# Two-layer trunk: conformer convolution, stick-breaking attention, convolution-gated FFN, gated embedding

A Trainium2 kernel in Tile, and a series of changes to it. Each change is traced through the code, then its result is given.

Layer 0 runs the conformer convolution and its FFN inside the stack `l0`; the attention phase and layer 1 follow in stacks of their own. Each product with a weight matrix is three float32r matmuls on a high part and a remainder of both operands, accumulated in PSUM and taken out by ScalarE or VectorE, with GpSimd helping on SBUF data. In the convolution phase the eight gated activations `hb` fill the 8 slots of tag `res`, and each half of the sequence runs `depthwise`, `conv_ln` and `pw2`, the last of which takes `res` slots again for the residual rows. Attention replaces the log-space cumulative sum by a reversed running product of sigmoids and passes its output through `o_dram`. Tile places all semaphores, and the tags' slot counts decide how far one stage may run ahead of another.

## The reference

~~~python
import math
import jax, jax.numpy as jnp
from jax import lax
import numpy as np
D_MODEL = 1024
BATCH = 1
SEQ = 1024
DEPTH = 2
N_A = DEPTH // 2
N_B = DEPTH - N_A
N_HEADS = 16
HEAD_DIM = D_MODEL // N_HEADS
CONV_W = 31
FFN_DIM = 2816
FFN_CONV_W = 3
PLE_DIM = 256
Q_BLOCK = 128
LN_EPS = 1e-5
DN_ALPHA = (2.0 * DEPTH) ** 0.25
DN_BETA = (8.0 * DEPTH) ** -0.25
kernel_name = "yoco_conformer_stickbreaking_hybrid"
def layer_norm(x, g, b):
    xf = x.astype(jnp.float32)
    mu = jnp.mean(xf, axis=-1, keepdims=True)
    var = jnp.mean(jnp.square(xf - mu), axis=-1, keepdims=True)
    y = (xf - mu) * lax.rsqrt(var + LN_EPS)
    return (y * g.astype(jnp.float32) + b.astype(jnp.float32)).astype(x.dtype)
def causal_dwconv(x, w, b):
    k = w.shape[0]
    y = lax.conv_general_dilated(
        x, w[:, None, :].astype(x.dtype), window_strides=(1,), padding=[(k - 1, 0)],
        dimension_numbers=("NWC", "WIO", "NWC"), feature_group_count=x.shape[-1])
    return y + b
def conformer_conv(x, pw1_w, pw1_b, dw_w, dw_b, ln_g, ln_b, pw2_w, pw2_b):
    h = x @ pw1_w + pw1_b
    a, g = jnp.split(h, 2, axis=-1)
    h = a * jax.nn.sigmoid(g)
    h = causal_dwconv(h, dw_w, dw_b)
    h = layer_norm(h, ln_g, ln_b)
    h = jax.nn.silu(h)
    return h @ pw2_w + pw2_b
def stick_breaking_attention(q, k, v):
    b, s, h, dh = q.shape
    nb = s // Q_BLOCK
    scale = 1.0 / math.sqrt(dh)
    kh = jnp.transpose(k, (0, 2, 1, 3))
    vh = jnp.transpose(v, (0, 2, 1, 3))
    qb = jnp.transpose(q.reshape(b, nb, Q_BLOCK, h, dh), (1, 0, 3, 2, 4))
    t0s = jnp.arange(nb, dtype=jnp.int32) * Q_BLOCK
    ts = jnp.arange(s, dtype=jnp.int32)
    def block(args):
        qblk, t0 = args
        z = jnp.einsum('bhqd,bhkd->bhqk', qblk, kh).astype(jnp.float32) * scale
        tq = t0 + jnp.arange(Q_BLOCK, dtype=jnp.int32)
        mask = ts[None, :] < tq[:, None]
        log_1m = jnp.where(mask, jax.nn.log_sigmoid(-z), 0.0)
        rev = lax.cumsum(log_1m, axis=3, reverse=True)
        log_a = jax.nn.log_sigmoid(z) + (rev - log_1m)
        a = jnp.where(mask, jnp.exp(log_a), 0.0)
        return jnp.einsum('bhqk,bhkd->bhqd', a.astype(vh.dtype), vh)
    out = lax.map(block, (qb, t0s))
    return jnp.transpose(out, (1, 0, 3, 2, 4)).reshape(b, s, h * dh)
def conv_gated_ffn(x, w_up, w_gate, conv_w, conv_b, w_down):
    u = x @ w_up
    g = causal_dwconv(x @ w_gate, conv_w, conv_b)
    return (jax.nn.silu(g) * u) @ w_down
def setup_inputs(seed: int = 0) -> dict:
    key = jax.random.key(seed)
    ks = jax.random.split(key, 32)
    D, F = D_MODEL, FFN_DIM
    def nrm(k, shape, scale):
        return jax.random.normal(k, shape, jnp.float32) * scale
    return {
        "x": nrm(ks[0], (BATCH, SEQ, D), 1.0),
        "p": nrm(ks[1], (DEPTH, BATCH, SEQ, PLE_DIM), 1.0),
        "a_pw1_w": nrm(ks[2], (N_A, D, 2 * D), D ** -0.5),
        "a_pw1_b": nrm(ks[3], (N_A, 2 * D), 0.02),
        "a_dw_w": nrm(ks[4], (N_A, CONV_W, D), CONV_W ** -0.5),
        "a_dw_b": nrm(ks[5], (N_A, D), 0.02),
        "a_ln_g": 1.0 + nrm(ks[6], (N_A, D), 0.02),
        "a_ln_b": nrm(ks[7], (N_A, D), 0.02),
        "a_pw2_w": nrm(ks[8], (N_A, D, D), D ** -0.5 * DN_BETA),
        "a_pw2_b": nrm(ks[9], (N_A, D), 0.02),
        "b_wq": nrm(ks[10], (N_B, D, D), D ** -0.5),
        "kv_wk": nrm(ks[11], (D, D), D ** -0.5),
        "kv_wv": nrm(ks[12], (D, D), D ** -0.5 * DN_BETA),
        "b_wo": nrm(ks[13], (N_B, D, D), D ** -0.5 * DN_BETA),
        "ln_mix_g": 1.0 + nrm(ks[14], (DEPTH, D), 0.02),
        "ln_mix_b": nrm(ks[15], (DEPTH, D), 0.02),
        "ffn_w_up": nrm(ks[16], (DEPTH, D, F), D ** -0.5),
        "ffn_w_gate": nrm(ks[17], (DEPTH, D, F), D ** -0.5),
        "ffn_conv_w": nrm(ks[18], (DEPTH, FFN_CONV_W, F), FFN_CONV_W ** -0.5),
        "ffn_conv_b": nrm(ks[19], (DEPTH, F), 0.02),
        "ffn_w_down": nrm(ks[20], (DEPTH, F, D), F ** -0.5 * DN_BETA),
        "ple_w_gate": nrm(ks[21], (DEPTH, D, D), D ** -0.5),
        "ple_w_proj": nrm(ks[22], (DEPTH, PLE_DIM, D), PLE_DIM ** -0.5 * DN_BETA),
        "ln_ffn_g": 1.0 + nrm(ks[23], (DEPTH, D), 0.02),
        "ln_ffn_b": nrm(ks[24], (DEPTH, D), 0.02),
    }
def reference(x, p, a_pw1_w, a_pw1_b, a_dw_w, a_dw_b, a_ln_g, a_ln_b, a_pw2_w, a_pw2_b,
              b_wq, kv_wk, kv_wv, b_wo, ln_mix_g, ln_mix_b,
              ffn_w_up, ffn_w_gate, ffn_conv_w, ffn_conv_b, ffn_w_down,
              ple_w_gate, ple_w_proj, ln_ffn_g, ln_ffn_b):
    b, s, d = x.shape
    k_shared = None
    v_shared = None
    for i in range(DEPTH):
        if i < N_A:
            mix = conformer_conv(x, a_pw1_w[i], a_pw1_b[i], a_dw_w[i], a_dw_b[i],
                                 a_ln_g[i], a_ln_b[i], a_pw2_w[i], a_pw2_b[i])
        else:
            j = i - N_A
            if k_shared is None:
                k_shared = (x @ kv_wk).reshape(b, s, N_HEADS, HEAD_DIM)
                v_shared = (x @ kv_wv).reshape(b, s, N_HEADS, HEAD_DIM)
            q = (x @ b_wq[j]).reshape(b, s, N_HEADS, HEAD_DIM)
            mix = stick_breaking_attention(q, k_shared, v_shared) @ b_wo[j]
        x = layer_norm(DN_ALPHA * x + mix, ln_mix_g[i], ln_mix_b[i])
        ffn = conv_gated_ffn(x, ffn_w_up[i], ffn_w_gate[i], ffn_conv_w[i], ffn_conv_b[i], ffn_w_down[i])
        ple = jax.nn.sigmoid(x @ ple_w_gate[i]) * (p[i] @ ple_w_proj[i])
        x = layer_norm(DN_ALPHA * x + ffn + ple, ln_ffn_g[i], ln_ffn_b[i])
    return x
_drawn_inputs = setup_inputs
def setup_inputs(seed=0):
    import zlib
    import numpy as np
    out = dict(_drawn_inputs(seed))
    spreads = {}
    factors = {'a_pw1_b': 8.0,
     'a_dw_b': 6.757,
     'a_ln_g': 62.629,
     'a_ln_b': 66.828,
     'a_pw2_b': 23.549,
     'ffn_conv_b': 8.0}
    for name, (base, spread) in spreads.items():
        noise = np.random.default_rng([zlib.crc32(name.encode()), seed]).standard_normal(out[name].shape)
        drawn = base * np.exp(spread * noise) if base else spread * noise
        out[name] = __import__('jax').numpy.asarray(drawn.astype(out[name].dtype))
    for name, factor in factors.items():
        out[name] = (out[name] * factor).astype(out[name].dtype)
    return out
~~~

## The kernel

This version passes the check below.

~~~python
from contextlib import ExitStack
import concourse.bass as bass
import concourse.tile as tile
from concourse import mybir
from concourse._compat import with_exitstack
from concourse.masks import make_identity
F32 = mybir.dt.float32
F32R = mybir.dt.float32r
I32 = mybir.dt.int32
BF16 = mybir.dt.bfloat16
AF = mybir.ActivationFunctionType
ALU = mybir.AluOpType
PSUM = bass.MemoryType.PSUM
DRAM = bass.MemoryType.DRAM
P = 128
D = 1024
S = 1024
KT = 8
HALF = 512
H = 16
DH = 64
CONV_W = 31
PAD = CONV_W - 1
F = 2816
FT = F // P
PLE = 256
EPS = 1e-5
ALPHA = (2.0 * 2) ** 0.25
NEG = -1.0e30
@with_exitstack
def trunk_kernel(ctx: ExitStack, tc, x, p, a_pw1_w, a_pw1_b, a_dw_w, a_dw_b, a_ln_g, a_ln_b, a_pw2_w, a_pw2_b,
                 b_wq, kv_wk, kv_wv, b_wo, ln_mix_g, ln_mix_b, ffn_w_up, ffn_w_gate, ffn_conv_w, ffn_conv_b,
                 ffn_w_down, ple_w_gate, ple_w_proj, ln_ffn_g, ln_ffn_b, out, stop=None):
    nc = tc.nc
    x2d = x[0]
    out2d = out[0]
    def pool(name, bufs=1, stack=ctx, **kw):
        return stack.enter_context(tc.tile_pool(name=name, bufs=bufs, reuse_waits="tile", **kw))
    const = pool("const")
    xtp = pool("xtp", 4)
    rawp = pool("rawp", 3)
    dram = pool("dram", 1, space=DRAM)
    def sub_l(eng, l, full, h):
        eng.tensor_tensor(out=l, in0=full, in1=h.bitcast(F32), op=ALU.subtract)
    def f32v(ap):
        return ap.bitcast(F32)
    ident = const.tile([P, P], F32, name="ident")
    make_identity(nc, ident)
    identb = const.tile([P, P], BF16, name="identb")
    nc.vector.tensor_copy(out=identb, in_=ident)
    maskb = const.tile([P, P], BF16, name="maskb")
    nc.gpsimd.memset(maskb, 0.0)
    nc.gpsimd.affine_select(out=maskb, in_=maskb, pattern=[[-1, P]], compare_op=ALU.is_gt, fill=NEG,
                            base=0, channel_multiplier=1)
    zero = const.tile([P, 1], F32, name="zero")
    nc.gpsimd.memset(zero, 0.0)
    vec_a = const.tile([P, P], F32, name="vec_a")
    vec_b = const.tile([P, 88], F32, name="vec_b")
    dwc = const.tile([P, KT, CONV_W], F32, name="dwc")
    def w_slab(src, kts, cols):
        return src.rearrange("(k p) n -> p k n", p=P)[:, kts, cols]
    class Weights:
        def __init__(self, wp):
            self.wp = wp
        def load(self, src, shape):
            a, b = shape
            n = a * b
            raw = rawp.tile([P, 1024], F32, name="raw")
            rv = raw[:, 0:n].rearrange("p (a b) -> p a b", a=a)
            nc.sync.dma_start(out=rv, in_=src)
            h = self.wp.tile([P, 1024], F32R, name="wh")
            l = self.wp.tile([P, 1024], F32R, name="wl")
            nc.scalar.copy(out=h[:, 0:n], in_=raw[:, 0:n])
            sub_l(nc.gpsimd, l[:, 0:n], raw[:, 0:n], h[:, 0:n])
            return (h[:, 0:n].rearrange("p (a b) -> p a b", a=a),
                    l[:, 0:n].rearrange("p (a b) -> p a b", a=a))
    def mm3(o, sh, sl, mh, ml, first, last):
        nc.tensor.matmul(out=o, lhsT=sh, rhs=mh, start=first, stop=False)
        nc.tensor.matmul(out=o, lhsT=sh, rhs=ml, start=False, stop=False)
        nc.tensor.matmul(out=o, lhsT=sl, rhs=mh, start=False, stop=last)
    def new_xT():
        return [[xtp.tile([P, KT, HALF], F32R, name="xT") for _ in range(2)] for _ in range(2)]
    def to_T(psp, src, xT, t):
        half, tt = divmod(t, 4)
        ps = psp.tile([P, 1024], F32, name="big")
        for k in range(KT):
            nc.tensor.transpose(out=ps[:, k * P:(k + 1) * P], in_=src[:, k * P:(k + 1) * P], identity=ident)
        pv = ps.rearrange("p (k t) -> p k t", k=KT)
        h, l = (xT[half][i][:, :, tt * P:(tt + 1) * P] for i in range(2))
        nc.scalar.copy(out=h, in_=pv)
        sub_l(nc.vector, l, pv, h)
    def bcast(pl, vec):
        t = pl.tile([P, 1024], F32, name="gb")
        nc.sync.dma_start(out=t, in_=vec.rearrange("(o n) -> o n", o=1).broadcast_to([P, 1024]))
        return t
    def ln_stats(pl, src):
        st = pl.tile([P, 2, 6], F32, name="st")
        for i in range(2):
            nc.vector.bn_stats(out=st[:, i, :], in_=src[:, i * HALF:(i + 1) * HALF])
        mv = pl.tile([P, 2], F32, name="mv")
        nc.vector.bn_aggr(out=mv, in_=st)
        ve = pl.tile([P, 1], F32, name="ve")
        nc.vector.tensor_scalar(out=ve, in0=mv[:, 1:2], scalar1=EPS, scalar2=None, op0=ALU.add)
        rstd = pl.tile([P, 1], F32, name="rstd")
        tmp = pl.tile([P, 1], F32, name="nt")
        nc.vector.tensor_scalar(out=tmp.bitcast(I32), in0=ve.bitcast(I32), scalar1=1, scalar2=None,
                                op0=ALU.logical_shift_right)
        nc.vector.tensor_scalar(out=rstd.bitcast(I32), in0=tmp.bitcast(I32), scalar1=-1.0, scalar2=float(0x5f3759df),
                                op0=ALU.mult, op1=ALU.add)
        for _ in range(3):
            nc.vector.scalar_tensor_tensor(out=tmp, in0=rstd, scalar=ve, in1=rstd, op0=ALU.mult, op1=ALU.mult)
            nc.vector.tensor_scalar(out=tmp, in0=tmp, scalar1=-0.5, scalar2=1.5, op0=ALU.mult, op1=ALU.add)
            nc.vector.tensor_tensor(out=rstd, in0=rstd, in1=tmp, op=ALU.mult)
        return mv, rstd
    def layer_norm(pl, src, dst, g, b):
        mv, rstd = ln_stats(pl, src)
        nc.vector.scalar_tensor_tensor(out=dst, in0=src, scalar=mv[:, 0:1], in1=g, op0=ALU.subtract, op1=ALU.mult)
        nc.vector.scalar_tensor_tensor(out=dst, in0=dst, scalar=rstd, in1=b, op0=ALU.mult, op1=ALU.add)
    def ffn_phase(i, xT, res, g, b, sb, wts, psp, finish):
        small = sb
        bias = vec_a if i == 0 else vec_b
        off = 40 if i == 0 else 0
        def cw(f, j):
            return bias[:, off + j * FT + f:off + j * FT + f + 1]
        def cb(f):
            return bias[:, off + 66 + f:off + 66 + f + 1]
        pT = [[sb.tile([P, S], F32R, name=nm, bufs=4) for _ in range(2)] for nm in ("hid_h", "hid_l")]
        for t2 in range(4):
            raw = rawp.tile([P, 1024], F32, name="raw")
            rv = raw[:, 0:512].rearrange("p (t e) -> p t e", t=2)
            nc.sync.dma_start(out=rv, in_=p[i, 0, t2 * 256:(t2 + 1) * 256, :].rearrange("(t p) e -> p t e", p=P))
            ps = psp.tile([P, HALF], F32, name="sm")
            for j in range(2):
                for t in range(2):
                    nc.tensor.transpose(out=ps[:, j * 256 + t * P:j * 256 + (t + 1) * P],
                                        in_=rv[:, t, j * P:(j + 1) * P], identity=ident)
            for j in range(2):
                h, l = (pT[q][j][:, t2 * 256:(t2 + 1) * 256] for q in range(2))
                nc.scalar.copy(out=h, in_=ps[:, j * 256:(j + 1) * 256])
                sub_l(nc.vector, l, ps[:, j * 256:(j + 1) * 256], h)
        def ple_tile(q, t, wg, wj):
            half, tt = divmod(t, 4)
            ts = slice(tt * P, (tt + 1) * P)
            ps = psp.tile([P, HALF], F32, name="sm")
            xh, xl = xT[half]
            for k in range(KT):
                wh, wl = wg[k // 4]
                mm3(ps[:, 0:256], xh[:, k, ts], xl[:, k, ts], wh[:, k % 4, :], wl[:, k % 4, :], k == 0, k == KT - 1)
            wh, wl = wj
            for k in range(2):
                mm3(ps[:, 256:512], pT[0][k][:, t * P:(t + 1) * P], pT[1][k][:, t * P:(t + 1) * P],
                    wh[:, k, :], wl[:, k, :], k == 0, k == 1)
            sg = sb.tile([P, 256], F32, name="sg", bufs=2)
            nc.scalar.activation(out=sg, in_=ps[:, 0:256], func=AF.Sigmoid)
            nc.vector.tensor_tensor(out=sg, in0=ps[:, 256:512], in1=sg, op=ALU.mult)
            rv = res[t][:, q * 256:(q + 1) * 256]
            nc.vector.scalar_tensor_tensor(out=rv, in0=rv, scalar=ALPHA, in1=sg, op0=ALU.mult, op1=ALU.add)
        for halves, qs in (((0, 1), (0, 1)), ((1, 0), (2, 3))):
            ws = {}
            for half in halves:
                for q in qs:
                    if q not in ws:
                        cs = slice(q * 256, (q + 1) * 256)
                        wg = [wts.load(w_slab(ple_w_gate[i], slice(kk * 4, kk * 4 + 4), cs), (4, 256))
                              for kk in range(2)]
                        ws[q] = (wg, wts.load(w_slab(ple_w_proj[i], slice(0, 2), cs), (2, 256)))
                    for t in range(half * 4, half * 4 + 4):
                        ple_tile(q, t, *ws[q])
        def up(f):
            cs = slice(f * P, (f + 1) * P)
            pss = []
            for w in (ffn_w_gate, ffn_w_up):
                wh, wl = wts.load(w_slab(w[i], slice(0, KT), cs), (KT, P))
                ps = psp.tile([P, 1024], F32, name="big")
                for half in range(2):
                    xh, xl = xT[half]
                    for k in range(KT):
                        mm3(ps[:, half * HALF:(half + 1) * HALF], wh[:, k, :], wl[:, k, :], xh[:, k, :], xl[:, k, :],
                            k == 0, k == KT - 1)
                pss.append(ps)
            pg, pu = pss
            acc = sb.tile([P, S], F32, name="acc", bufs=2)
            nc.scalar.activation(out=acc, in_=pg, func=AF.Identity, bias=cb(f), scale=cw(f, 2))
            for sh, j in ((1, 1), (2, 0)):
                nc.vector.scalar_tensor_tensor(out=acc[:, sh:], in0=pg[:, 0:S - sh], scalar=cw(f, j), in1=acc[:, sh:],
                                               op0=ALU.mult, op1=ALU.add)
            nc.scalar.activation(out=acc, in_=acc, func=AF.Silu)
            nc.vector.tensor_tensor(out=acc, in0=acc, in1=pu, op=ALU.mult)
            h = sb.tile([P, S], F32R, name="hid_h", bufs=4)
            l = sb.tile([P, S], F32R, name="hid_l", bufs=4)
            nc.scalar.copy(out=h, in_=acc)
            sub_l(nc.vector, l, acc, h)
            return h, l
        def down_w(f):
            return wts.load(ffn_w_down[i][f * P:(f + 1) * P, :].rearrange("p (a n) -> p a n", a=1), (1, 1024))
        def down(hids, dws, halves):
            n = len(hids)
            for half in halves:
                for t in range(half * 4, half * 4 + 4):
                    ts = slice(t * P, (t + 1) * P)
                    for c in range(2):
                        cs = slice(c * HALF, (c + 1) * HALF)
                        ps = psp.tile([P, HALF], F32, name="sm")
                        for j, ((h, l), (wh, wl)) in enumerate(zip(hids, dws)):
                            mm3(ps, h[:, ts], l[:, ts], wh[:, 0, cs], wl[:, 0, cs], j == 0, j == n - 1)
                        rv = res[t][:, cs]
                        nc.vector.tensor_tensor(out=rv, in0=rv, in1=ps, op=ALU.add)
        groups = [(2 * j, 2 * j + 1) for j in range(FT // 2)]
        pend = []
        for j, (f0, f1) in enumerate(groups):
            hids = [up(f0), up(f1)]
            if pend:
                down(*pend.pop(), (0, 1))
            pend.append((hids, [down_w(f0), down_w(f1)]))
        down(*pend.pop(), (0, 1))
        for t in range(8):
            layer_norm(small, res[t], res[t], g, b)
            finish(t)
    class Both:
        def __init__(self, big, sm):
            self.big, self.sm = big, sm
        def tile(self, shape, dt, name):
            return (self.big if name == "big" else self.sm).tile(shape, dt, name=name)
    with ExitStack() as l0:
        wts = Weights(pool("wp", 6, l0))
        resp = pool("resp", 8, l0)
        xT = new_xT()
        x1T = [None, None]
        hb = []
        res = []
        with ExitStack() as ph:
            sb = pool("cv", 1, ph)
            ps_c = pool("ps_c", 2, ph, space=PSUM)
            stage = sb.tile([P, P], F32, name="stage", bufs=2)
            nc.sync.dma_start(out=stage[0:16], in_=a_pw1_b[0].rearrange("(k p) -> k p", p=P))
            nc.sync.dma_start(out=stage[16:24], in_=a_dw_b[0].rearrange("(k p) -> k p", p=P))
            nc.sync.dma_start(out=stage[24:32], in_=a_ln_g[0].rearrange("(k p) -> k p", p=P))
            nc.sync.dma_start(out=stage[32:40], in_=a_ln_b[0].rearrange("(k p) -> k p", p=P))
            nc.sync.dma_start(out=stage[40:106], in_=ffn_conv_w[0].rearrange("w (k p) -> (w k) p", p=P))
            nc.sync.dma_start(out=stage[106:128], in_=ffn_conv_b[0].rearrange("(k p) -> k p", p=P))
            ps = ps_c.tile([P, HALF], F32, name="sm")
            nc.tensor.transpose(out=ps[:, 0:P], in_=stage, identity=ident)
            nc.vector.tensor_copy(out=vec_a, in_=ps[:, 0:P])
            stage = sb.tile([P, P], F32, name="stage", bufs=2)
            nc.sync.dma_start(out=stage[0:66], in_=ffn_conv_w[1].rearrange("w (k p) -> (w k) p", p=P))
            nc.sync.dma_start(out=stage[66:88], in_=ffn_conv_b[1].rearrange("(k p) -> k p", p=P))
            ps = ps_c.tile([P, HALF], F32, name="sm")
            nc.tensor.transpose(out=ps[:, 0:88], in_=stage[0:88], identity=ident[0:88, 0:88])
            nc.vector.tensor_copy(out=vec_b, in_=ps[:, 0:88])
            for q in range(2):
                stage = sb.tile([P, P], F32, name="stage", bufs=2)
                for c in range(4):
                    nc.sync.dma_start(out=stage[c * CONV_W:(c + 1) * CONV_W],
                                      in_=a_dw_w[0][:, (q * 4 + c) * P:(q * 4 + c + 1) * P])
                ps = ps_c.tile([P, HALF], F32, name="sm")
                n = 4 * CONV_W
                nc.tensor.transpose(out=ps[:, 0:n], in_=stage[0:n], identity=ident[0:n, 0:n])
                nc.vector.tensor_copy(out=dwc[:, q * 4:(q + 1) * 4, :],
                                      in_=ps[:, 0:n].rearrange("p (c w) -> p c w", c=4))
            for t in range(8):
                raw = rawp.tile([P, 1024], F32, name="raw")
                nc.sync.dma_start(out=raw, in_=x2d[t * P:(t + 1) * P, :])
                to_T(ps_c, raw, xT, t)
            for c in range(KT):
                wa = wts.load(w_slab(a_pw1_w[0], slice(0, KT), slice(c * P, (c + 1) * P)), (KT, P))
                wg = wts.load(w_slab(a_pw1_w[0], slice(0, KT), slice(D + c * P, D + (c + 1) * P)), (KT, P))
                hbt = resp.tile([P, PAD + S], F32, name="res")
                hb.append(hbt)
                nc.gpsimd.memset(hbt[:, 0:PAD], 0.0)
                for half in range(2):
                    xh, xl = xT[half]
                    ps = ps_c.tile([P, 1024], F32, name="big")
                    for o, (wh, wl) in ((HALF, wg), (0, wa)):
                        for k in range(KT):
                            mm3(ps[:, o:o + HALF], wh[:, k, :], wl[:, k, :], xh[:, k, :], xl[:, k, :], k == 0, k == KT - 1)
                    hs = hbt[:, PAD + half * HALF:PAD + (half + 1) * HALF]
                    nc.scalar.activation(out=hs, in_=ps[:, HALF:], func=AF.Sigmoid, bias=vec_a[:, 8 + c:9 + c])
                    nc.vector.scalar_tensor_tensor(out=hs, in0=ps[:, 0:HALF], scalar=vec_a[:, c:c + 1], in1=hs,
                                                   op0=ALU.add, op1=ALU.mult)
            gbp = pool("gbc", 3, ph)
            b2, g1, b1 = bcast(gbp, a_pw2_b[0]), bcast(gbp, ln_mix_g[0]), bcast(gbp, ln_mix_b[0])
            def depthwise(half):
                ys = []
                for c in range(KT):
                    y = sb.tile([P, HALF], F32, name="y", bufs=8)
                    o = half * HALF
                    nc.vector.tensor_scalar(out=y, in0=hb[c][:, o:o + HALF], scalar1=dwc[:, c, 0:1],
                                            scalar2=vec_a[:, 16 + c:17 + c], op0=ALU.mult, op1=ALU.add)
                    for j in range(1, CONV_W):
                        nc.vector.scalar_tensor_tensor(out=y, in0=hb[c][:, o + j:o + j + HALF], scalar=dwc[:, c, j:j + 1],
                                                       in1=y, op0=ALU.mult, op1=ALU.add)
                    ys.append(y)
                return ys
            def conv_ln(half, ys):
                yns = []
                for tt in range(4):
                    ps = ps_c.tile([P, 1024], F32, name="big")
                    for c in range(KT):
                        nc.tensor.transpose(out=ps[:, c * P:(c + 1) * P], in_=ys[c][:, tt * P:(tt + 1) * P],
                                            identity=ident)
                    mv, rstd = ln_stats(sb, ps)
                    nb = sb.tile([P, 1], F32, name="nb")
                    nc.vector.scalar_tensor_tensor(out=nb, in0=mv[:, 0:1], scalar=-1.0, in1=rstd, op0=ALU.mult,
                                                   op1=ALU.mult)
                    yn = sb.tile([P, 1024], F32, name="yn", bufs=4)
                    nc.scalar.activation(out=yn, in_=ps, func=AF.Identity, bias=nb, scale=rstd)
                    yns.append(yn)
                hh = xtp.tile([P, KT, HALF], F32R, name="xT")
                hl = xtp.tile([P, KT, HALF], F32R, name="xT")
                for c in range(KT):
                    ps = ps_c.tile([P, HALF], F32, name="sm")
                    for tt in range(4):
                        nc.tensor.transpose(out=ps[:, tt * P:(tt + 1) * P], in_=yns[tt][:, c * P:(c + 1) * P],
                                            identity=ident)
                    sl = sb.tile([P, HALF], F32, name="sl", bufs=2)
                    nc.scalar.activation(out=sl, in_=ps, func=AF.Silu, bias=vec_a[:, 32 + c:33 + c],
                                         scale=vec_a[:, 24 + c:25 + c])
                    nc.scalar.copy(out=hh[:, c, :], in_=sl)
                    sub_l(nc.gpsimd, hl[:, c, :], sl, hh[:, c, :])
                return hh, hl
            def pw2(half, hh, hl):
                ts4 = range(half * 4, half * 4 + 4)
                for t in ts4:
                    r = resp.tile([P, PAD + S], F32, name="res")[:, 0:1024]
                    nc.sync.dma_start(out=r, in_=x2d[t * P:(t + 1) * P, :])
                    nc.vector.scalar_tensor_tensor(out=r, in0=r, scalar=ALPHA, in1=b2, op0=ALU.mult, op1=ALU.add)
                    res.append(r)
                for cc in range(4):
                    cs = slice(cc * 256, (cc + 1) * 256)
                    ws = [wts.load(w_slab(a_pw2_w[0], slice(kk * 4, kk * 4 + 4), cs), (4, 256)) for kk in range(2)]
                    for t in ts4:
                        tl = slice((t % 4) * P, (t % 4 + 1) * P)
                        ps = ps_c.tile([P, HALF], F32, name="sm")
                        for k in range(KT):
                            wh, wl = ws[k // 4]
                            mm3(ps[:, 0:256], hh[:, k, tl], hl[:, k, tl], wh[:, k % 4, :], wl[:, k % 4, :],
                                k == 0, k == KT - 1)
                        rv = res[t][:, cs]
                        nc.vector.tensor_tensor(out=rv, in0=rv, in1=ps[:, 0:256], op=ALU.add)
                for t in ts4:
                    layer_norm(sb, res[t], res[t], g1, b1)
                x1T[half] = [xtp.tile([P, KT, HALF], F32R, name="xT") for _ in range(2)]
                for t in ts4:
                    to_T(ps_c, res[t], x1T, t)
            for half in range(2):
                ys = depthwise(half)
                hh, hl = conv_ln(half, ys)
                pw2(half, hh, hl)
        if stop == "x1":
            for t in range(8):
                nc.sync.dma_start(out=out2d[t * P:(t + 1) * P, :], in_=res[t])
            return
        x2d_dram = dram.tile([S, D], F32, name="x2_dram")
        with ExitStack() as ph:
            sb = pool("f0", 1, ph)
            ps_big = pool("ps_f0", 2, ph, space=PSUM)
            ps_sm = pool("ps_f0s", 4, ph, space=PSUM)
            psp = Both(ps_big, ps_sm)
            gbp = pool("gbf", 2, ph)
            g2, b2 = bcast(gbp, ln_ffn_g[0]), bcast(gbp, ln_ffn_b[0])
            x2T = [None, None]
            def finish(t):
                nc.sync.dma_start(out=x2d_dram[t * P:(t + 1) * P, :], in_=res[t])
                if t % 4 == 0:
                    x2T[t // 4] = [xtp.tile([P, KT, HALF], F32R, name="xT") for _ in range(2)]
                to_T(psp, res[t], x2T, t)
            ffn_phase(0, x1T, res, g2, b2, sb, wts, psp, finish)
        if stop == "x2":
            for t in range(8):
                nc.sync.dma_start(out=out2d[t * P:(t + 1) * P, :], in_=res[t])
            return
    o_dram = dram.tile([D, S], F32, name="o_dram")
    with ExitStack() as ph:
        sb = pool("at", 1, ph)
        wts = Weights(pool("wpa", 4, ph))
        ps_z = pool("ps_z", 2, ph, space=PSUM)
        ps_t = pool("ps_t", 2, ph, space=PSUM)
        ps_p = pool("ps_p", 1, ph, space=PSUM)
        def proj_qk(w, hp, scale):
            wh, wl = wts.load(w_slab(w, slice(0, KT), slice(hp * P, (hp + 1) * P)), (KT, P))
            h = sb.tile([P, S], F32R, name="qk_h", bufs=4)
            l = sb.tile([P, S], F32R, name="qk_l", bufs=4)
            for half in range(2):
                hs = slice(half * HALF, (half + 1) * HALF)
                ps = ps_p.tile([P, HALF], F32, name="pj")
                xh, xl = x2T[half]
                for k in range(KT):
                    mm3(ps, wh[:, k, :], wl[:, k, :], xh[:, k, :], xl[:, k, :], k == 0, k == KT - 1)
                nc.scalar.activation(out=h[:, hs], in_=ps, func=AF.Copy, scale=scale)
                nc.vector.scalar_tensor_tensor(out=l[:, hs], in0=ps, scalar=scale, in1=f32v(h[:, hs]),
                                               op0=ALU.mult, op1=ALU.subtract)
            return h, l
        def proj_v(q):
            cs = slice(q * 256, (q + 1) * 256)
            ws = [wts.load(w_slab(kv_wv, slice(kk * 4, kk * 4 + 4), cs), (4, 256)) for kk in range(2)]
            vs = [sb.tile([P, KT, 2, P], F32R, name="v", bufs=3) for _ in range(2)]
            for t in range(8):
                half, tt = divmod(t, 4)
                ts = slice(tt * P, (tt + 1) * P)
                xh, xl = x2T[half]
                ps = ps_p.tile([P, HALF], F32, name="pj")
                for k in range(KT):
                    wh, wl = ws[k // 4]
                    mm3(ps[:, 0:256], xh[:, k, ts], xl[:, k, ts], wh[:, k % 4, :], wl[:, k % 4, :], k == 0, k == KT - 1)
                for j in range(2):
                    for s in range(2):
                        pv = ps[:, (2 * j + s) * DH:(2 * j + s + 1) * DH]
                        h = vs[j][:, t, s, s * DH:(s + 1) * DH]
                        nc.scalar.copy(out=h, in_=pv)
                        sub_l(nc.vector, vs[j][:, t, s, (1 - s) * DH:(2 - s) * DH], pv, h)
            return vs
        def z_row(q, k, s, qb):
            sl = slice(s * DH, (s + 1) * DH)
            n = (qb + 1) * P
            ps = ps_z.tile([P, 1024], F32, name="z")
            qs = slice(qb * P, (qb + 1) * P)
            for c0 in range(0, n, HALF):
                w = max(256, min(HALF, n - c0))
                diag = n <= c0 + HALF
                for j, (a, b) in enumerate(((0, 0), (0, 1), (1, 0))):
                    nc.tensor.matmul(out=ps[:, c0:c0 + w], lhsT=q[a][sl, qs], rhs=k[b][sl, c0:c0 + w],
                                     start=(j == 0), stop=(j == 2 and not diag))
                if diag:
                    nc.tensor.matmul(out=ps[:, n - P:n], lhsT=identb, rhs=maskb, start=False, stop=True)
            a = sb.tile([P, S], F32, name="a", bufs=6)
            r = sb.tile([P, S], F32, name="rr", bufs=2)
            nc.scalar.activation(out=a[:, 0:n], in_=ps[:, 0:n], func=AF.Sigmoid)
            nc.scalar.activation(out=ps[:, 0:n], in_=ps[:, 0:n], func=AF.Sigmoid, scale=-1.0)
            nc.vector.tensor_tensor_scan(out=r[:, 1:n][:, ::-1], data0=ps[:, 1:n][:, ::-1],
                                         data1=zero.broadcast_to([P, n - 1]), initial=1.0, op0=ALU.mult, op1=ALU.add)
            nc.gpsimd.tensor_tensor(out=a[:, 0:n - 1], in0=a[:, 0:n - 1], in1=r[:, 1:n], op=ALU.mult)
            return a
        def unit(hp, s, half, q, k, v):
            rows = [z_row(q, k, s, half * 4 + i) for i in range(4)]
            av = ps_p.tile([P, HALF], F32, name="av")
            nkb = half * 4 + 4
            for kb in range(nkb):
                i0 = max(kb - half * 4, 0)
                n0 = i0 * P
                ps = ps_t.tile([P, HALF], F32, name="tp")
                for i in range(i0, 4):
                    nc.tensor.transpose(out=ps[:, i * P:(i + 1) * P], in_=rows[i][:, kb * P:(kb + 1) * P],
                                        identity=ident)
                ah = sb.tile([P, HALF], F32R, name="ah", bufs=3)
                al = sb.tile([P, HALF], F32R, name="al", bufs=3)
                nc.scalar.copy(out=ah[:, n0:], in_=ps[:, n0:])
                sub_l(nc.vector, al[:, n0:], ps[:, n0:], ah[:, n0:])
                nc.tensor.matmul(out=av[:, n0:], lhsT=v[:, kb, s, :], rhs=ah[:, n0:], start=(kb == 0), stop=False)
                nc.tensor.matmul(out=av[:, n0:], lhsT=v[:, kb, s, :], rhs=al[:, n0:], start=False, stop=(kb == nkb - 1))
            m = slice(s * DH, (s + 1) * DH)
            e = slice((1 - s) * DH, (2 - s) * DH)
            o = sb.tile([P, HALF], F32, name="o", bufs=2)
            nc.scalar.copy(out=o[m, :], in_=av[e, :])
            nc.vector.tensor_tensor(out=o[m, :], in0=o[m, :], in1=av[m, :], op=ALU.add)
            r0 = hp * P + s * DH
            nc.sync.dma_start(out=o_dram[r0:r0 + DH, half * HALF:(half + 1) * HALF], in_=o[m, :])
        def proj(hp):
            if hp % 2 == 0:
                vs.extend(proj_v(hp // 2))
            return proj_qk(b_wq[0], hp, 1.0 / DH ** 0.5), proj_qk(kv_wk, hp, 1.0)
        vs = []
        cur = proj(0)
        for hp in range(8):
            q, k = cur
            for half in range(2):
                for s in range(2):
                    unit(hp, s, half, q, k, vs[hp])
            if hp < 7:
                cur = proj(hp + 1)
    with ExitStack() as l1:
        wts = Weights(pool("wp1", 6, l1))
        resp = pool("resp1", 8, l1)
        res = [None] * 8
        x3T = [None, None]
        with ExitStack() as ph:
            sb = pool("wo", 1, ph)
            ps_o = pool("ps_o", 2, ph, space=PSUM)
            gbp = pool("gbo", 2, ph)
            g, b = bcast(gbp, ln_mix_g[1]), bcast(gbp, ln_mix_b[1])
            for half in range(2):
                oT = [xtp.tile([P, KT, HALF], F32R, name="xT") for _ in range(2)]
                for kk in range(4):
                    raw = rawp.tile([P, 1024], F32, name="raw")
                    rv = raw.rearrange("p (k t) -> p k t", k=2)
                    nc.sync.dma_start(out=rv, in_=o_dram.rearrange("(k p) t -> p k t", p=P)[
                        :, 2 * kk:2 * kk + 2, half * HALF:(half + 1) * HALF])
                    h, l = (oT[j][:, 2 * kk:2 * kk + 2, :] for j in range(2))
                    nc.scalar.copy(out=h, in_=rv)
                    sub_l(nc.vector, l, rv, h)
                ts4 = range(half * 4, half * 4 + 4)
                for t in ts4:
                    res[t] = resp.tile([P, 1024], F32, name="res")
                    nc.sync.dma_start(out=res[t], in_=x2d_dram[t * P:(t + 1) * P, :])
                for cc in range(4):
                    cs = slice(cc * 256, (cc + 1) * 256)
                    ws = [wts.load(w_slab(b_wo[0], slice(kk * 4, kk * 4 + 4), cs), (4, 256)) for kk in range(2)]
                    for t in ts4:
                        tl = slice((t % 4) * P, (t % 4 + 1) * P)
                        ps = ps_o.tile([P, HALF], F32, name="sm")
                        for kx in range(KT):
                            wh, wl = ws[kx // 4]
                            mm3(ps[:, 0:256], oT[0][:, kx, tl], oT[1][:, kx, tl], wh[:, kx % 4, :], wl[:, kx % 4, :],
                                kx == 0, kx == KT - 1)
                        rv = res[t][:, cs]
                        nc.vector.scalar_tensor_tensor(out=rv, in0=rv, scalar=ALPHA, in1=ps[:, 0:256],
                                                       op0=ALU.mult, op1=ALU.add)
                x3T[half] = [xtp.tile([P, KT, HALF], F32R, name="xT") for _ in range(2)]
                for t in ts4:
                    layer_norm(sb, res[t], res[t], g, b)
                    to_T(ps_o, res[t], x3T, t)
        if stop == "x3":
            for t in range(8):
                nc.sync.dma_start(out=out2d[t * P:(t + 1) * P, :], in_=res[t])
            return
        with ExitStack() as ph:
            sb = pool("f1", 1, ph)
            ps_big = pool("ps_f1", 2, ph, space=PSUM)
            ps_sm = pool("ps_f1s", 4, ph, space=PSUM)
            gbp = pool("gbf1", 2, ph)
            g, b = bcast(gbp, ln_ffn_g[1]), bcast(gbp, ln_ffn_b[1])
            def finish1(t):
                nc.sync.dma_start(out=out2d[t * P:(t + 1) * P, :], in_=res[t])
            ffn_phase(1, x3T, res, g, b, sb, wts, Both(ps_big, ps_sm), finish1)
_INS = ["x", "p", "a_pw1_w", "a_pw1_b", "a_dw_w", "a_dw_b", "a_ln_g", "a_ln_b", "a_pw2_w", "a_pw2_b",
        "b_wq", "kv_wk", "kv_wv", "b_wo", "ln_mix_g", "ln_mix_b", "ffn_w_up", "ffn_w_gate", "ffn_conv_w", "ffn_conv_b",
        "ffn_w_down", "ple_w_gate", "ple_w_proj", "ln_ffn_g", "ln_ffn_b"]
def kernel(**inputs):
    import numpy as _np
    import concourse.bacc as _bacc
    from concourse.bass_utils import run_bass_kernel_spmd as _run
    nc = _bacc.Bacc("TRN2", target_bir_lowering=False, num_devices=1, dynamic_dma_scratch_size=1024)
    arrays, args = {}, []
    for name in _INS:
        a = _np.ascontiguousarray(inputs[name])
        arrays[f"in_{name}"] = a
        args.append(nc.dram_tensor(f"in_{name}", a.shape, mybir.dt.from_np(a.dtype), kind="ExternalInput").ap())
    args.append(nc.dram_tensor("out_0", (1, S, D), F32, kind="ExternalOutput").ap())
    with tile.TileContext(nc) as tc:
        trunk_kernel(tc, *args)
    r = _run(nc, [arrays], core_ids=[0])
    return r.results[0]["out_0"]
~~~

## The check

Each version is built for the chip and then run in the instruction-level simulator with its race detector on. The run must end, and the outputs must be finite and agree with the reference within bounds. A version can fail by a data race (a PSUM bank conflict among them), a semaphore race, a deadlock, NaN or inf, wrong values, a read of memory that it has not written, or a refusal by the build. The simulator fills memory that was never written with NaN and refuses most reads of bytes that still belong to an earlier tile. Tile gives a tile its slot at its first write; tiles of one tag take their slots in the order in which the code first writes them, while other ready work may be reordered; a deadlock over slots is found when the kernel is built.

## Change 1, to the kernel above

~~~diff
--- before.py
+++ after.py
@@ -27,6 +27,7 @@
 EPS = 1e-5
 ALPHA = (2.0 * 2) ** 0.25
 NEG = -1.0e30
+N_DVE = 21
 @with_exitstack
 def trunk_kernel(ctx: ExitStack, tc, x, p, a_pw1_w, a_pw1_b, a_dw_w, a_dw_b, a_ln_g, a_ln_b, a_pw2_w, a_pw2_b,
                  b_wq, kv_wk, kv_wv, b_wo, ln_mix_g, ln_mix_b, ffn_w_up, ffn_w_gate, ffn_conv_w, ffn_conv_b,
@@ -216,21 +217,24 @@
         for t in range(8):
             layer_norm(small, res[t], res[t], g, b)
             finish(t)
-    class Both:
-        def __init__(self, big, sm):
-            self.big, self.sm = big, sm
+    class Psum:
+        def __init__(self, **pools):
+            self.pools = pools
         def tile(self, shape, dt, name):
-            return (self.big if name == "big" else self.sm).tile(shape, dt, name=name)
+            ps = self.pools[name]
+            ps.append(ps.pop(0))
+            return ps[-1].tile(shape, dt, name=name)
     with ExitStack() as l0:
         wts = Weights(pool("wp", 6, l0))
         resp = pool("resp", 8, l0)
+        ps_big, ps_sm = pool("ps_big", 2, l0, space=PSUM), pool("ps_sm", 2, l0, space=PSUM)
         xT = new_xT()
         x1T = [None, None]
         hb = []
         res = []
         with ExitStack() as ph:
             sb = pool("cv", 1, ph)
-            ps_c = pool("ps_c", 2, ph, space=PSUM)
+            ps_c = Psum(big=[ps_big], sm=[ps_sm], acc=[pool("ps_acc", 2, ph, space=PSUM)])
             stage = sb.tile([P, P], F32, name="stage", bufs=2)
             nc.sync.dma_start(out=stage[0:16], in_=a_pw1_b[0].rearrange("(k p) -> k p", p=P))
             nc.sync.dma_start(out=stage[16:24], in_=a_dw_b[0].rearrange("(k p) -> k p", p=P))
@@ -281,14 +285,26 @@
             b2, g1, b1 = bcast(gbp, a_pw2_b[0]), bcast(gbp, ln_mix_g[0]), bcast(gbp, ln_mix_b[0])
             def depthwise(half):
                 ys = []
+                o = half * HALF
                 for c in range(KT):
+                    def tap(j):
+                        return hb[c][:, o + j:o + j + HALF], dwc[:, c, j:j + 1]
+                    yp = sb.tile([P, HALF], F32, name="yp", bufs=2)
+                    v, w = tap(N_DVE)
+                    nc.scalar.activation(out=yp, in_=v, func=AF.Identity, scale=w, bias=vec_a[:, 16 + c:17 + c])
+                    for j in range(N_DVE + 1, CONV_W):
+                        v, w = tap(j)
+                        pr = sb.tile([P, HALF], F32, name="pr", bufs=3)
+                        nc.scalar.mul(pr, v, w)
+                        nc.gpsimd.tensor_tensor(out=yp, in0=yp, in1=pr, op=ALU.add)
+                    acc = ps_c.tile([P, HALF], F32, name="acc")
+                    v, w = tap(0)
+                    nc.vector.tensor_scalar(out=acc, in0=v, scalar1=w, scalar2=None, op0=ALU.mult)
+                    for j in range(1, N_DVE):
+                        v, w = tap(j)
+                        nc.vector.scalar_tensor_tensor(out=acc, in0=v, scalar=w, in1=acc, op0=ALU.mult, op1=ALU.add)
                     y = sb.tile([P, HALF], F32, name="y", bufs=8)
-                    o = half * HALF
-                    nc.vector.tensor_scalar(out=y, in0=hb[c][:, o:o + HALF], scalar1=dwc[:, c, 0:1],
-                                            scalar2=vec_a[:, 16 + c:17 + c], op0=ALU.mult, op1=ALU.add)
-                    for j in range(1, CONV_W):
-                        nc.vector.scalar_tensor_tensor(out=y, in0=hb[c][:, o + j:o + j + HALF], scalar=dwc[:, c, j:j + 1],
-                                                       in1=y, op0=ALU.mult, op1=ALU.add)
+                    nc.vector.tensor_tensor(out=y, in0=acc, in1=yp, op=ALU.add)
                     ys.append(y)
                 return ys
             def conv_ln(half, ys):
@@ -353,9 +369,7 @@
         x2d_dram = dram.tile([S, D], F32, name="x2_dram")
         with ExitStack() as ph:
             sb = pool("f0", 1, ph)
-            ps_big = pool("ps_f0", 2, ph, space=PSUM)
-            ps_sm = pool("ps_f0s", 4, ph, space=PSUM)
-            psp = Both(ps_big, ps_sm)
+            psp = Psum(big=[ps_big], sm=[pool("ps_sm2", 2, ph, space=PSUM), ps_sm])
             gbp = pool("gbf", 2, ph)
             g2, b2 = bcast(gbp, ln_ffn_g[0]), bcast(gbp, ln_ffn_b[0])
             x2T = [None, None]
@@ -520,7 +534,7 @@
             g, b = bcast(gbp, ln_ffn_g[1]), bcast(gbp, ln_ffn_b[1])
             def finish1(t):
                 nc.sync.dma_start(out=out2d[t * P:(t + 1) * P, :], in_=res[t])
-            ffn_phase(1, x3T, res, g, b, sb, wts, Both(ps_big, ps_sm), finish1)
+            ffn_phase(1, x3T, res, g, b, sb, wts, Psum(big=[ps_big], sm=[ps_sm]), finish1)
 _INS = ["x", "p", "a_pw1_w", "a_pw1_b", "a_dw_w", "a_dw_b", "a_ln_g", "a_ln_b", "a_pw2_w", "a_pw2_b",
         "b_wq", "kv_wk", "kv_wv", "b_wo", "ln_mix_g", "ln_mix_b", "ffn_w_up", "ffn_w_gate", "ffn_conv_w", "ffn_conv_b",
         "ffn_w_down", "ple_w_gate", "ple_w_proj", "ln_ffn_g", "ln_ffn_b"]
~~~

It splits each depthwise convolution between ScalarE/GpSimd (`yp`, `pr`) and a VectorE accumulator `acc` in PSUM, and serves PSUM tiles through a `Psum` class over pools opened in `l0`. Two things are to be checked: whether `depthwise(1)` can get its `acc`, `yp` and `y` slots while `pw2(0)` waits for `hb` slots, and whether the pools fit in PSUM and SBUF in each phase.

`pw2(0)` asks for four `res` tiles while `hb[0]` to `hb[7]` hold all 8 slots until `depthwise(1)` has read them. Its matmuls fill the 2 slots of `ps_sm`, because `nc.vector.tensor_tensor(out=rv, in0=rv, in1=ps[:, 0:256], op=ALU.add)` needs `res[t]`. `depthwise` writes other tags: `acc` and `yp` with 2 slots each, released by the add into `y`, and `pr` with 3, released by the GpSimd add. The 8 `y` slots of half 0 return with the transposes of `conv_ln(0)`, which read no `res`. So `depthwise(1)` finishes all 8 channels, and `hb` is released.

PSUM holds `big` 2 x 2, `sm` 2 and `acc` 2, 8 banks; in the FFN phase `ps_sm2` takes the 2 banks of `ps_acc`.

In SBUF the convolution phase needs 2912 (`const`) + 65536 (`xtp`) + 12288 (`rawp`) + 49152 (`wp`) + 33792 (`resp`) + 48352 (`cv`) + 12288 (`gbc`) = 224320 bytes per partition. The Trainium skill's SBUF page gives 224 KiB; less `dynamic_dma_scratch_size=1024`, 228352 remain. `f0` and `gbf` need less than `cv` and `gbc`.

Verdict: it passes the check.

Result: the version passed the check.

## Change 2, on top of change 1

~~~diff
--- before.py
+++ after.py
@@ -234,7 +234,7 @@
         res = []
         with ExitStack() as ph:
             sb = pool("cv", 1, ph)
-            ps_c = Psum(big=[ps_big], sm=[ps_sm], acc=[pool("ps_acc", 2, ph, space=PSUM)])
+            ps_c = pool("ps_c", 2, ph, space=PSUM)
             stage = sb.tile([P, P], F32, name="stage", bufs=2)
             nc.sync.dma_start(out=stage[0:16], in_=a_pw1_b[0].rearrange("(k p) -> k p", p=P))
             nc.sync.dma_start(out=stage[16:24], in_=a_dw_b[0].rearrange("(k p) -> k p", p=P))
~~~

It gives the convolution phase its own two-buffer pool `ps_c` for the tags `big`, `sm` and `acc`, while `ps_big` and `ps_sm` stay open in `l0`. Two things are to be checked: whether the banks of `ps_c` fit in PSUM beside what the two outer pools hold, and whether `psp` in the FFN phase finds its slots free after `ps_c` closes.

`ps_c = pool("ps_c", 2, ph, space=PSUM)` serves three tags. A `big` tile is `[P, 1024]` F32, 4 KiB per partition; `sm` and `acc` are `[P, HALF]` F32, 2 KiB each. The PSUM page of the Trainium skill gives 8 banks of 2 KiB, so two slots of each tag come to 2 x (2 + 1 + 1) = 8 banks, the whole 16 KiB.

`ps_big` and `ps_sm` are entered on `l0`, before `ph` opens, and stay open until `l0` ends. Both carry tiles: `psp = Psum(big=[ps_big], sm=[pool("ps_sm2", 2, ph, space=PSUM), ps_sm])` draws the FFN phase's tiles from them. That sizes `ps_big` at 2 x 2 = 4 banks and `ps_sm` at 2, so 6 are taken through the whole of `l0` and 2 are left for `ps_c`, which wants 8.

The second place holds by itself: once `ps_c` has closed with its `ph`, 6 banks plus 2 for `ps_sm2` make 8. The convolution phase comes first in `l0`, and there is no room for `ps_c` in it, so the build cannot place the pool.

Verdict: the build refuses it.

Result: the version was refused by the build.

~~~text
ValueError: Not enough space for pool "ps_c" with 16 kb per partition, max_allocated=0 in MemoryType.PSUM. There was 2 banks left
  Pool allocated at kernel.py:39
  line 553, in kernel: trunk_kernel(tc, *args)
~~~

## Change 3, on top of change 1

~~~diff
--- before.py
+++ after.py
@@ -217,24 +217,22 @@
         for t in range(8):
             layer_norm(small, res[t], res[t], g, b)
             finish(t)
-    class Psum:
-        def __init__(self, **pools):
-            self.pools = pools
+    class Both:
+        def __init__(self, big, sm):
+            self.big, self.sm = big, sm
         def tile(self, shape, dt, name):
-            ps = self.pools[name]
-            ps.append(ps.pop(0))
-            return ps[-1].tile(shape, dt, name=name)
+            return (self.big if name == "big" else self.sm).tile(shape, dt, name=name)
     with ExitStack() as l0:
         wts = Weights(pool("wp", 6, l0))
         resp = pool("resp", 8, l0)
-        ps_big, ps_sm = pool("ps_big", 2, l0, space=PSUM), pool("ps_sm", 2, l0, space=PSUM)
+        psp = Both(pool("ps_big", 2, l0, space=PSUM), pool("ps_sm", 4, l0, space=PSUM))
         xT = new_xT()
         x1T = [None, None]
         hb = []
         res = []
         with ExitStack() as ph:
             sb = pool("cv", 1, ph)
-            ps_c = Psum(big=[ps_big], sm=[ps_sm], acc=[pool("ps_acc", 2, ph, space=PSUM)])
+            ps_c = psp
             stage = sb.tile([P, P], F32, name="stage", bufs=2)
             nc.sync.dma_start(out=stage[0:16], in_=a_pw1_b[0].rearrange("(k p) -> k p", p=P))
             nc.sync.dma_start(out=stage[16:24], in_=a_dw_b[0].rearrange("(k p) -> k p", p=P))
@@ -297,7 +295,7 @@
                         pr = sb.tile([P, HALF], F32, name="pr", bufs=3)
                         nc.scalar.mul(pr, v, w)
                         nc.gpsimd.tensor_tensor(out=yp, in0=yp, in1=pr, op=ALU.add)
-                    acc = ps_c.tile([P, HALF], F32, name="acc")
+                    acc = psp.tile([P, HALF], F32, name="sm")
                     v, w = tap(0)
                     nc.vector.tensor_scalar(out=acc, in0=v, scalar1=w, scalar2=None, op0=ALU.mult)
                     for j in range(1, N_DVE):
@@ -369,7 +367,6 @@
         x2d_dram = dram.tile([S, D], F32, name="x2_dram")
         with ExitStack() as ph:
             sb = pool("f0", 1, ph)
-            psp = Psum(big=[ps_big], sm=[pool("ps_sm2", 2, ph, space=PSUM), ps_sm])
             gbp = pool("gbf", 2, ph)
             g2, b2 = bcast(gbp, ln_ffn_g[0]), bcast(gbp, ln_ffn_b[0])
             x2T = [None, None]
@@ -534,7 +531,7 @@
             g, b = bcast(gbp, ln_ffn_g[1]), bcast(gbp, ln_ffn_b[1])
             def finish1(t):
                 nc.sync.dma_start(out=out2d[t * P:(t + 1) * P, :], in_=res[t])
-            ffn_phase(1, x3T, res, g, b, sb, wts, Psum(big=[ps_big], sm=[ps_sm]), finish1)
+            ffn_phase(1, x3T, res, g, b, sb, wts, Both(ps_big, ps_sm), finish1)
 _INS = ["x", "p", "a_pw1_w", "a_pw1_b", "a_dw_w", "a_dw_b", "a_ln_g", "a_ln_b", "a_pw2_w", "a_pw2_b",
         "b_wq", "kv_wk", "kv_wv", "b_wo", "ln_mix_g", "ln_mix_b", "ffn_w_up", "ffn_w_gate", "ffn_conv_w", "ffn_conv_b",
         "ffn_w_down", "ple_w_gate", "ple_w_proj", "ln_ffn_g", "ln_ffn_b"]
~~~

It replaces `Psum` with `Both`, opens one `psp` for all of `l0`, and takes the depthwise accumulator `acc` from the four-slot tag `sm`. Two things are to be checked: whether the first-write order of `sm` lets `depthwise(1)` finish reading `hb` before `pw2(0)` needs `res` slots, and whether the pools of `psp` fit in PSUM through both phases.

`acc = psp.tile([P, HALF], F32, name="sm")` puts the accumulator into the 4-slot tag that `pw2` also uses. In code order `pw2(0)` writes 4 x 4 = 16 `sm` tiles before the first `acc` of `depthwise(1)`, and tiles of one tag are first written in that order.

`pw2(0)` begins with `r = resp.tile([P, PAD + S], F32, name="res")[:, 0:1024]`, but all 8 `res` slots belong to `hb[0]` to `hb[7]`. Its matmuls for `cc` 0 fill the 4 `sm` slots. Their reader, `nc.vector.tensor_tensor(out=rv, in0=rv, in1=ps[:, 0:256], op=ALU.add)`, needs the unloaded `res[t]`, so the fifth tile waits and every `acc` of `depthwise(1)` waits behind it. Without `acc`, taps 0 to 20 of every `hb[c]` are unread, so no `hb` slot is freed and `res` waits on. ScalarE and GpSimd complete `yp` for two channels, and the third `yp` waits too, since a `yp` slot is released by the add with `acc`. The circle is closed.

The banks do fit: `psp` takes 2 x 2 + 4 = 8 in both phases.

Verdict: it deadlocks.

Result: the version deadlocked.

~~~text
DeadlockException: Deadlock detected!
Tile res_1805 (needed by I-1806, InstDMACopy from kernel.py::339) is waiting for a slot of tag 'res' (without tag= or offset=, a tile's tag is its name) of pool 'resp' (bufs=8); all of that tag's slots are held by res_1062, res_250, res_366, res_482, res_598, res_714, res_830, res_946.
Tile yp_2521 (needed by I-2522, InstActivation from kernel.py::292) is waiting for a slot of tag 'yp' (without tag= or offset=, a tile's tag is its name) of pool 'cv' (bufs=2); all of that tag's slots are held by yp_2415, yp_2468.
Tile pr_2532 (needed by I-2533, InstActivation from kernel.py::296) is waiting for a slot of tag 'pr' (without tag= or offset=, a tile's tag is its name) of pool 'cv' (bufs=3); all of that tag's slots are held by pr_2523, pr_2526, pr_2529.
[cut]
~~~

## Change 4, to the kernel above

~~~diff
--- before.py
+++ after.py
@@ -27,6 +27,7 @@
 EPS = 1e-5
 ALPHA = (2.0 * 2) ** 0.25
 NEG = -1.0e30
+N_DVE = 21
 @with_exitstack
 def trunk_kernel(ctx: ExitStack, tc, x, p, a_pw1_w, a_pw1_b, a_dw_w, a_dw_b, a_ln_g, a_ln_b, a_pw2_w, a_pw2_b,
                  b_wq, kv_wk, kv_wv, b_wo, ln_mix_g, ln_mix_b, ffn_w_up, ffn_w_gate, ffn_conv_w, ffn_conv_b,
@@ -216,21 +217,24 @@
         for t in range(8):
             layer_norm(small, res[t], res[t], g, b)
             finish(t)
-    class Both:
-        def __init__(self, big, sm):
-            self.big, self.sm = big, sm
+    class Psum:
+        def __init__(self, **pools):
+            self.pools = pools
         def tile(self, shape, dt, name):
-            return (self.big if name == "big" else self.sm).tile(shape, dt, name=name)
+            ps = self.pools[name]
+            ps.append(ps.pop(0))
+            return ps[-1].tile(shape, dt, name=name)
     with ExitStack() as l0:
         wts = Weights(pool("wp", 6, l0))
         resp = pool("resp", 8, l0)
+        ps_big, ps_sm = pool("ps_big", 2, l0, space=PSUM), pool("ps_sm", 2, l0, space=PSUM)
         xT = new_xT()
         x1T = [None, None]
         hb = []
         res = []
         with ExitStack() as ph:
             sb = pool("cv", 1, ph)
-            ps_c = pool("ps_c", 2, ph, space=PSUM)
+            ps_c = Psum(big=[ps_big], sm=[ps_sm], acc=[pool("ps_acc", 2, ph, space=PSUM)])
             stage = sb.tile([P, P], F32, name="stage", bufs=2)
             nc.sync.dma_start(out=stage[0:16], in_=a_pw1_b[0].rearrange("(k p) -> k p", p=P))
             nc.sync.dma_start(out=stage[16:24], in_=a_dw_b[0].rearrange("(k p) -> k p", p=P))
@@ -353,9 +357,7 @@
         x2d_dram = dram.tile([S, D], F32, name="x2_dram")
         with ExitStack() as ph:
             sb = pool("f0", 1, ph)
-            ps_big = pool("ps_f0", 2, ph, space=PSUM)
-            ps_sm = pool("ps_f0s", 4, ph, space=PSUM)
-            psp = Both(ps_big, ps_sm)
+            psp = Psum(big=[ps_big], sm=[pool("ps_sm2", 2, ph, space=PSUM), ps_sm])
             gbp = pool("gbf", 2, ph)
             g2, b2 = bcast(gbp, ln_ffn_g[0]), bcast(gbp, ln_ffn_b[0])
             x2T = [None, None]
@@ -520,7 +522,7 @@
             g, b = bcast(gbp, ln_ffn_g[1]), bcast(gbp, ln_ffn_b[1])
             def finish1(t):
                 nc.sync.dma_start(out=out2d[t * P:(t + 1) * P, :], in_=res[t])
-            ffn_phase(1, x3T, res, g, b, sb, wts, Both(ps_big, ps_sm), finish1)
+            ffn_phase(1, x3T, res, g, b, sb, wts, Psum(big=[ps_big], sm=[ps_sm]), finish1)
 _INS = ["x", "p", "a_pw1_w", "a_pw1_b", "a_dw_w", "a_dw_b", "a_ln_g", "a_ln_b", "a_pw2_w", "a_pw2_b",
         "b_wq", "kv_wk", "kv_wv", "b_wo", "ln_mix_g", "ln_mix_b", "ffn_w_up", "ffn_w_gate", "ffn_conv_w", "ffn_conv_b",
         "ffn_w_down", "ple_w_gate", "ple_w_proj", "ln_ffn_g", "ln_ffn_b"]
~~~

It adds an unused `N_DVE`, opens `ps_big` and `ps_sm` in `l0`, and routes PSUM requests through a rotating `Psum` class, leaving the depthwise code unchanged. Two things are to be checked: whether `ps_big`, `ps_sm`, `ps_acc` and `ps_sm2` stay within eight banks in each phase, and whether alternating `sm` tiles between `ps_sm2` and `ps_sm` leaves every tile a slot that gets released.

`ps_big` has two slots of `[P, 1024]` F32, two banks each, so 4 banks; `ps_sm` has two one-bank slots, so 2. Even with two one-bank slots counted for `ps_acc`, the convolution phase stays at 4 + 2 + 2 = 8. `ps_acc` closes with its `ph`, and the FFN phase adds `ps_sm2` with 2 banks: again 8. Layer 1 binds `ps_big` and `ps_sm` anew to `ps_f1` and `ps_f1s`, 4 + 4, after `l0` has closed. All three phases fit.

In the FFN phase `ps.append(ps.pop(0))` rotates the list, so `sm` tiles go to `ps_sm2`, `ps_sm`, `ps_sm2` and so on, two slots in each. Every such tile is filled by its own transposes or matmuls and emptied at once: by the copies into `pT`, by the sigmoid and product of `ple_tile`, or by the add into `res[t]` in `down`. None of those readers waits for a later `sm` tile. `big` keeps 2 slots, for `pg` and `pu`, both emptied within `up`, and later for the `to_T` of `finish`. The convolution phase has two slots each of `big` and `sm`, as with the old `ps_c`. Each slot is thus released for its next tile.

Verdict: it passes the check.

Result: the version passed the check.

## Change 5, to the kernel above

~~~diff
--- before.py
+++ after.py
@@ -224,6 +224,7 @@
     with ExitStack() as l0:
         wts = Weights(pool("wp", 6, l0))
         resp = pool("resp", 8, l0)
+        psp = Both(pool("ps_big", 2, l0, space=PSUM), pool("ps_sm", 4, l0, space=PSUM))
         xT = new_xT()
         x1T = [None, None]
         hb = []
@@ -353,9 +354,6 @@
         x2d_dram = dram.tile([S, D], F32, name="x2_dram")
         with ExitStack() as ph:
             sb = pool("f0", 1, ph)
-            ps_big = pool("ps_f0", 2, ph, space=PSUM)
-            ps_sm = pool("ps_f0s", 4, ph, space=PSUM)
-            psp = Both(ps_big, ps_sm)
             gbp = pool("gbf", 2, ph)
             g2, b2 = bcast(gbp, ln_ffn_g[0]), bcast(gbp, ln_ffn_b[0])
             x2T = [None, None]
~~~

It opens the FFN phase's PSUM pools at the start of `l0` as `psp`, while the convolution phase keeps its own `ps_c`. Two things are to be checked: whether the banks of `psp` and `ps_c` can share PSUM while both sets of pools are open, and whether every later use of `psp`, `ps_big` and `ps_sm` still finds a defined name and an open pool.

`psp = Both(pool("ps_big", 2, l0, space=PSUM), pool("ps_sm", 4, l0, space=PSUM))` enters both pools on `l0`, so they are open from before the convolution phase until after the FFN phase. Their tiles come from `ffn_phase` and `finish`: `big` is `[P, 1024]` F32, two 2 KiB banks, times 2 slots; `sm` is one bank, times 4 slots. That is 4 + 4 = 8 banks, all that the PSUM page of the Trainium skill counts.

`ps_c = pool("ps_c", 2, ph, space=PSUM)` is opened inside that span and still serves the convolution phase. With two slots each of `big` and `sm` it needs 2 x 2 + 2 x 1 = 6 banks, 12 KiB. Eight of eight are already owned, so none is left for it.

The names hold: `finish` and the call of `ffn_phase` in layer 0 read the `psp` of `l0`, still open there, and layer 1 binds `ps_big` and `ps_sm` to `ps_f1` and `ps_f1s` before `Both(ps_big, ps_sm)`. The build stops on the space for `ps_c`.

Verdict: the build refuses it.

Result: the version was refused by the build.

~~~text
ValueError: Not enough space for pool "ps_c" with 12 kb per partition, max_allocated=0 in MemoryType.PSUM. There was 0 banks left
  Pool allocated at kernel.py:38
  line 537, in kernel: trunk_kernel(tc, *args)
~~~

## Change 6, on top of change 1

~~~diff
--- before.py
+++ after.py
@@ -217,24 +217,22 @@
         for t in range(8):
             layer_norm(small, res[t], res[t], g, b)
             finish(t)
-    class Psum:
-        def __init__(self, **pools):
-            self.pools = pools
+    class Both:
+        def __init__(self, big, sm):
+            self.big, self.sm = big, sm
         def tile(self, shape, dt, name):
-            ps = self.pools[name]
-            ps.append(ps.pop(0))
-            return ps[-1].tile(shape, dt, name=name)
+            return (self.big if name == "big" else self.sm).tile(shape, dt, name=name)
     with ExitStack() as l0:
         wts = Weights(pool("wp", 6, l0))
         resp = pool("resp", 8, l0)
-        ps_big, ps_sm = pool("ps_big", 2, l0, space=PSUM), pool("ps_sm", 2, l0, space=PSUM)
+        psp = Both(pool("ps_big", 2, l0, space=PSUM), pool("ps_sm", 4, l0, space=PSUM))
         xT = new_xT()
         x1T = [None, None]
         hb = []
         res = []
         with ExitStack() as ph:
             sb = pool("cv", 1, ph)
-            ps_c = Psum(big=[ps_big], sm=[ps_sm], acc=[pool("ps_acc", 2, ph, space=PSUM)])
+            ps_c = psp
             stage = sb.tile([P, P], F32, name="stage", bufs=2)
             nc.sync.dma_start(out=stage[0:16], in_=a_pw1_b[0].rearrange("(k p) -> k p", p=P))
             nc.sync.dma_start(out=stage[16:24], in_=a_dw_b[0].rearrange("(k p) -> k p", p=P))
@@ -297,7 +295,7 @@
                         pr = sb.tile([P, HALF], F32, name="pr", bufs=3)
                         nc.scalar.mul(pr, v, w)
                         nc.gpsimd.tensor_tensor(out=yp, in0=yp, in1=pr, op=ALU.add)
-                    acc = ps_c.tile([P, HALF], F32, name="acc")
+                    acc = psp.tile([P, HALF], F32, name="sm")
                     v, w = tap(0)
                     nc.vector.tensor_scalar(out=acc, in0=v, scalar1=w, scalar2=None, op0=ALU.mult)
                     for j in range(1, N_DVE):
@@ -369,7 +367,9 @@
         x2d_dram = dram.tile([S, D], F32, name="x2_dram")
         with ExitStack() as ph:
             sb = pool("f0", 1, ph)
-            psp = Psum(big=[ps_big], sm=[pool("ps_sm2", 2, ph, space=PSUM), ps_sm])
+            ps_big = pool("ps_f0", 2, ph, space=PSUM)
+            ps_sm = pool("ps_f0s", 4, ph, space=PSUM)
+            psp = Both(ps_big, ps_sm)
             gbp = pool("gbf", 2, ph)
             g2, b2 = bcast(gbp, ln_ffn_g[0]), bcast(gbp, ln_ffn_b[0])
             x2T = [None, None]
@@ -534,7 +534,7 @@
             g, b = bcast(gbp, ln_ffn_g[1]), bcast(gbp, ln_ffn_b[1])
             def finish1(t):
                 nc.sync.dma_start(out=out2d[t * P:(t + 1) * P, :], in_=res[t])
-            ffn_phase(1, x3T, res, g, b, sb, wts, Psum(big=[ps_big], sm=[ps_sm]), finish1)
+            ffn_phase(1, x3T, res, g, b, sb, wts, Both(ps_big, ps_sm), finish1)
 _INS = ["x", "p", "a_pw1_w", "a_pw1_b", "a_dw_w", "a_dw_b", "a_ln_g", "a_ln_b", "a_pw2_w", "a_pw2_b",
         "b_wq", "kv_wk", "kv_wv", "b_wo", "ln_mix_g", "ln_mix_b", "ffn_w_up", "ffn_w_gate", "ffn_conv_w", "ffn_conv_b",
         "ffn_w_down", "ple_w_gate", "ple_w_proj", "ln_ffn_g", "ln_ffn_b"]
~~~

It replaces `Psum` with `Both`, serves the convolution phase and `acc` from an `l0`-wide `psp`, and opens `ps_f0` and `ps_f0s` for the FFN phase. Two things are to be checked: whether `ps_f0` and `ps_f0s` fit in PSUM while the `l0` pools are open, and whether `sm` slot order lets `depthwise(1)` release `hb` before `pw2(0)` needs `res` slots.

`psp = Both(pool("ps_big", 2, l0, space=PSUM), pool("ps_sm", 4, l0, space=PSUM))` is entered on `l0`, and `ps_c = psp` gives it the tiles of the convolution phase. `big` takes two slots of two banks and `sm` four of one: 8 banks, all of PSUM, held until `l0` ends. The FFN phase, still inside `l0`, opens `ps_big = pool("ps_f0", 2, ph, space=PSUM)`. Its `big` tiles need 2 x 4 KiB = 8 KiB, 4 banks, and 0 are free. Rebinding the name `psp` closes no pool. Here the build stops.

The second place is broken as well. `acc` now belongs to tag `sm`, so the accumulators of `depthwise(1)` come after the 16 `sm` tiles of `pw2(0)`. Those drain only once `res[t]` is loaded, the `res` slots are held by `hb`, and `hb` is released only by `depthwise(1)`. That circle belongs to scheduling, which happens on leaving the `TileContext`; the space for `ps_f0` is refused earlier, inside the call of `trunk_kernel`.

Verdict: the build refuses it.

Result: the version was refused by the build.

~~~text
ValueError: Not enough space for pool "ps_f0" with 8 kb per partition, max_allocated=0 in MemoryType.PSUM. There was 0 banks left
  Pool allocated at kernel.py:39
  line 553, in kernel: trunk_kernel(tc, *args)
~~~
